# A change to a kernel

A Trainium2 kernel in Tile. Each change is traced through the code before it is run; then its result is given, and at the end why.

## The inputs

From the reference program:

~~~python
D_MODEL = 1024
BATCH = 1
SEQ = 256
DEPTH = 2
MIX_WIDTH = D_MODEL
GM_HEADS = 4
GM_WIDTH = MIX_WIDTH // 2
GM_HEAD_DIM = GM_WIDTH // GM_HEADS
GM_CHUNK = 128
GLA_HEADS = 4
GLA_WIDTH = MIX_WIDTH - GM_WIDTH
GLA_DV = GLA_WIDTH // GLA_HEADS
GLA_KEY_WIDTH = GLA_WIDTH // 2
GLA_DK = GLA_KEY_WIDTH // GLA_HEADS
GLA_GATE_RANK = 16
GLA_TAU = 16.0
GLA_CHUNK = 64
IN_COLS = 2 * GM_WIDTH + 2 * GLA_KEY_WIDTH + 2 * GLA_WIDTH + GLA_GATE_RANK
D_FF = 2816
N_EXPERTS = 8
TOP_K = 2
D_FF_EXPERT = 3584
N_DENSE = (DEPTH + 1) // 2
N_MOE = DEPTH // 2
LN_EPS = 1e-5
RMS_EPS = 1e-6
DEEPNORM_ALPHA = (2 * DEPTH) ** 0.25
DEEPNORM_BETA = (8 * DEPTH) ** -0.25
kernel_name = 'hybrid_gmlp_gla_deepnorm_moe'
_drawn_inputs = setup_inputs
def setup_inputs(seed: int = 0) -> dict:
    key = jax.random.key(seed)
    ks = jax.random.split(key, 22)
    nrm = jax.random.normal
    f32 = jnp.float32
    D = D_MODEL
    return {
        'x': nrm(ks[0], (BATCH, SEQ, D), f32),
        'w_in': nrm(ks[1], (DEPTH, D, IN_COLS), f32) * D ** -0.5,
        'gm_ws': nrm(ks[2], (DEPTH, GM_HEADS, GM_CHUNK, GM_CHUNK), f32) * GM_CHUNK ** -0.5,
        'gm_bs': 1.0 + 0.1 * nrm(ks[3], (DEPTH, GM_HEADS, GM_CHUNK), f32),
        'gm_ln_g': 1.0 + 0.1 * nrm(ks[4], (DEPTH, GM_WIDTH), f32),
        'gm_ln_b': 0.02 * nrm(ks[5], (DEPTH, GM_WIDTH), f32),
        'gla_wa2': nrm(ks[6], (DEPTH, GLA_GATE_RANK, GLA_KEY_WIDTH), f32) * GLA_GATE_RANK ** -0.5,
        'gla_ba': 0.1 * nrm(ks[7], (DEPTH, GLA_KEY_WIDTH), f32),
        'gla_norm_g': 1.0 + 0.1 * nrm(ks[8], (DEPTH, GLA_WIDTH), f32),
        'w_out': nrm(ks[9], (DEPTH, MIX_WIDTH, D), f32) * MIX_WIDTH ** -0.5 * DEEPNORM_BETA,
        'ln_mix_g': 1.0 + 0.1 * nrm(ks[10], (DEPTH, D), f32),
        'ln_mix_b': 0.02 * nrm(ks[11], (DEPTH, D), f32),
        'ffn_w_gate': nrm(ks[12], (N_DENSE, D, D_FF), f32) * D ** -0.5,
        'ffn_w_up': nrm(ks[13], (N_DENSE, D, D_FF), f32) * D ** -0.5,
        'ffn_w_down': nrm(ks[14], (N_DENSE, D_FF, D), f32) * D_FF ** -0.5 * DEEPNORM_BETA,
        'router_w': nrm(ks[15], (N_MOE, D, N_EXPERTS), f32) * D ** -0.5,
        'exp_w_gate': nrm(ks[16], (N_MOE, N_EXPERTS, D, D_FF_EXPERT), f32) * D ** -0.5,
        'exp_w_up': nrm(ks[17], (N_MOE, N_EXPERTS, D, D_FF_EXPERT), f32) * D ** -0.5,
        'exp_w_down': nrm(ks[18], (N_MOE, N_EXPERTS, D_FF_EXPERT, D), f32) * D_FF_EXPERT ** -0.5 * DEEPNORM_BETA,
        'ln_ffn_g': 1.0 + 0.1 * nrm(ks[19], (DEPTH, D), f32),
        'ln_ffn_b': 0.02 * nrm(ks[20], (DEPTH, D), f32),
    }
def setup_inputs(seed=0):
    import zlib
    import numpy as np
    out = dict(_drawn_inputs(seed))
    spreads = {}
    factors = {'gm_ln_b': 8.0, 'gla_ba': 5.099}
    for name, (base, spread) in spreads.items():
        noise = np.random.default_rng([zlib.crc32(name.encode()), seed]).standard_normal(out[name].shape)
        drawn = base * np.exp(spread * noise) if base else spread * noise
        out[name] = __import__('jax').numpy.asarray(drawn.astype(out[name].dtype))
    for name, factor in factors.items():
        out[name] = (out[name] * factor).astype(out[name].dtype)
    return out
~~~

## The kernel

This version passes the check below. Parts that the changes do not touch are left out, as marked.

~~~python
from contextlib import ExitStack
import concourse.bass as bass
import concourse.tile as tile
from concourse import mybir
from concourse.masks import make_identity
from concourse._compat import with_exitstack
F32 = mybir.dt.float32
F32R = mybir.dt.float32r
I32 = mybir.dt.int32
ET = mybir.EngineType
AF = mybir.ActivationFunctionType
ALU = mybir.AluOpType
AX = mybir.AxisListType
P = 128
D = 1024
KT = D // P
DEPTH = 2
H = 4
FF = 2816
FE = 3584
NE = 8
ALPHA = float((2 * DEPTH) ** 0.25)
LN_EPS = 1e-5
# ... lines 24 to 30 stand in the diff
HALF = 64
LEAD_E = 12
@with_exitstack
def trunk(ctx: ExitStack, tc: tile.TileContext, x, w_in, gm_ws, gm_bs, gm_ln_g, gm_ln_b, gla_wa2, gla_ba,
          gla_norm_g, w_out, ln_mix_g, ln_mix_b, ffn_g, ffn_u, ffn_d, router_w, exp_g, exp_u, exp_d,
          ln_ffn_g, ln_ffn_b, out):
    nc = tc.nc
    x = x[0]
    out = out[0]
    const = ctx.enter_context(tc.tile_pool(name="const", bufs=1))
    wt = ctx.enter_context(tc.tile_pool(name="wt", bufs=1))
    act = ctx.enter_context(tc.tile_pool(name="act", bufs=2))
    mix_only = ctx.enter_context(ExitStack())
    mix = mix_only.enter_context(tc.tile_pool(name="mix", bufs=1))
    ps_y = ctx.enter_context(tc.tile_pool(name="psy", bufs=4, space=bass.MemoryType.PSUM))
    ps_w = ctx.enter_context(tc.tile_pool(name="psw", bufs=4, space=bass.MemoryType.PSUM))
    def f4(name, dt=F32, shape=(P, D)):
        return act.tile(list(shape), dt, tag="f4", name=name, bufs=2)
    def s2(name, dt=F32, shape=(P, 512)):
        return act.tile(list(shape), dt, tag="s2", name=name, bufs=6)
    def s1(name, dt=F32, shape=(P, 256)):
        return mix.tile(list(shape), dt, tag="s1", name=name, bufs=7)
# ... lines 53 to 59 stand in the diff
        return ps_w.tile(list(shape), dt, tag="w", name=name)
    ctx.enter_context(tc.manual_schedule())
    xf = [f4(f"xin{tb}") for tb in range(2)]
    nc.sync.dma_start(xf[0], x[0:P, :])
    warm = const.tile([P, 1], F32, name="warm")
    nc.vector.memset(warm, 0.0)
    nc.scalar.activation(warm, warm, AF.Gelu)
    ident = const.tile([P, P], F32, name="ident")
    make_identity(nc, ident)
    tri = s2("tri")[:, 0:P]
    nc.gpsimd.memset(tri, 1.0 / TAU)
    nc.gpsimd.affine_select(tri, tri, pattern=[[1, P]], compare_op=ALU.is_ge, fill=0.0, base=0,
                            channel_multiplier=-1)
    nc.gpsimd.memset(tri[0:64, 64:128], 0.0)
    suf = s2("suf")[:, 0:P]
    nc.gpsimd.memset(suf, 1.0 / TAU)
    nc.gpsimd.affine_select(suf, suf, pattern=[[-1, P]], compare_op=ALU.is_ge, fill=0.0, base=-1,
                            channel_multiplier=1)
    nc.gpsimd.memset(suf[64:128, 0:64], 0.0)
    cmask = mix.tile([P, 2], F32, name="cmask")
# ... lines 80 to 82 left out
    tri_r = mix.tile([P, P], F32R, name="tri_r")
    nc.vector.tensor_copy(tri_r, tri)
    suf_r = mix.tile([P, P], F32R, name="suf_r")
    nc.vector.tensor_copy(suf_r, suf)
    cind_r = mix.tile([P, 2], F32R, name="cind_r")
# ... lines 88 to 93 left out
    for tb in range(2):
        t = mix.tile([P, 2, 2, P], F32, name=f"qbd{tb}")
        nc.gpsimd.memset(t, 0.0)
        qbd.append(t)
        t = mix.tile([P, H, P], F32, name=f"scT{tb}")
        nc.gpsimd.memset(t, 0.0)
        scT.append(t)
    idle = list(range(NS))
    room = [wt] * NS
    class Stream:
        def __init__(self):
            self.plan, self.index, self.parts, self.raw, self.held = [], {}, {}, {}, {}
# ... lines 106 to 111 left out
        def add(self, key, src, a, b, pieces=1, ticks=4, whole=False):
# ... lines 113 to 115 left out
            self.plan.append((src, a, b, pieces, self.at))
            self.at += ticks
        def cols(self, key, w, c0, n, pieces=(1, 1), ticks=None, whole=()):
            v = w[:, c0:c0 + n].rearrange("(k p) n -> p k n", p=P)
            kk = 2048 // n
            for u in range(KT // kk):
                self.add((*key, u), v[:, u * kk:u * kk + kk, :], kk, n, pieces[u] if kk > 2 else 1, ticks or kk,
                         u in whole)
        def rows(self, key, w, r0, ticks=4, pieces=1, order="(k p) n -> p k n"):
            self.add(key, w[r0:r0 + 256, :].rearrange(order, p=P), 2, D, pieces, ticks)
        def slot(self, name, dt, a, b):
            n = idle.pop(0)
            t = room[n].tile([P, 2048], dt, tag=f"w{n}", name=name)
            return t[:, 0:a * b].rearrange("p (a b) -> p a b", a=a), n
        def load(self):
            i = self.loaded
            src, a, b, pieces, _ = self.plan[i]
            self.raw[i] = r, _ = self.slot(f"r{i}", F32, a, b)
# ... lines 134 to 140 left out
        def converting(self):
# ... lines 142 to 145 left out
            r, slot = self.raw.pop(i)
            if i in self.whole:
                self.parts[i] = r, None
                self.held[i] = slot,
                self.split += 1
                return
            h, sh = self.slot(f"h{i}", F32R, a, b)
            l, sl = self.slot(f"l{i}", F32R, a, b)
# ... lines 154 to 157 left out
            idle.append(slot)
            self.parts[i] = h, l
            self.held[i] = sh, sl
            self.split += 1
        def pump(self, most=100, lead=None):
            lead = lead or self.lead
            while True:
                while self.loaded < len(self.plan) and (
                        len(idle) > 1 + max(0, self.freed + self.reserve - self.split)):
                    self.load()
                if not most or self.split >= min(self.cap, len(self.plan)) or len(idle) < 2:
# ... lines 169 to 178 left out
        def drop(self, key):
            i = self.index[key]
            if i not in self.whole:
                sh, sl = self.held[i]
                self.held[i] = sh,
                idle.append(sl)
        def free(self, key):
            assert self.index[key] == self.freed, (key, self.index[key], self.freed)
            self.parts.pop(self.freed)
            idle.extend(self.held.pop(self.freed))
            self.freed += 1
    W = Stream()
    class Task:
        def __init__(self, gen):
            self.gen, self.wait, self.over = gen, 0, False
            side.append(self)
            self.step()
        def step(self):
            try:
                self.wait = next(self.gen)
            except StopIteration:
                self.over = True
        def finish(self):
            while not self.over:
                self.step()
# ... lines 204 to 214 left out
    def mm3(ps, xh, xl, wh, wl, start, stop):
        nc.tensor.matmul(ps, xh, wh, start=start, stop=False)
        nc.tensor.matmul(ps, xh, wl, start=False, stop=False)
        nc.tensor.matmul(ps, xl, wh, start=False, stop=stop)
# ... lines 219 to 223 left out
    def load_gb(g, b, nm):
        r = []
        for v, n in ((g, "g"), (b, "b")):
            r.append([])
            for hf in range(2):
                t = s2(f"{n}{nm}{hf}")
                nc.gpsimd.dma_start(t, bcast(v[hf * 512:hf * 512 + 512], 512))
                r[-1].append(t)
        return r
    def rsqrt(dst, src, eps, n):
        nc.vector.tensor_scalar(dst, src, eps, None, op0=ALU.add)
        nc.gpsimd.tensor_tensor(dst, dst, mhalf[:, 0:n], op=ALU.pow)
    def norm(y, st, gt, bt, nm):
        mv = tiny(f"mv{nm}", 2)
        nc.vector.bn_aggr(mv, st)
        rs = tiny(f"rs{nm}", 1)
        rsqrt(rs, mv[:, 1:2], LN_EPS, 1)
        for hf in range(2):
# ... lines 242 to 250 stand in the diff
            for j in range(4):
                c = (hf * 4 + j) * P
                nc.tensor.transpose(tp[:, j, :], xf[tb][:, c:c + P], ident)
            split(xh[:, hf * 4:hf * 4 + 4, :], xl[:, hf * 4:hf * 4 + 4, :], tp)
            if hf == 0:
                yield 1
    def ln_T(py, tb, gb, nm, xT, lag, release):
        W.hold = True
        st = tiny(f"st{nm}{tb}", 12)
        for hf in range(2):
            s = slice(hf * 512, hf * 512 + 512)
            nc.vector.scalar_tensor_tensor(xf[tb][:, s], xf[tb][:, s], ALPHA, py[tb][hf], op0=ALU.mult, op1=ALU.add)
            nc.vector.bn_stats(st[:, hf * 6:hf * 6 + 6], xf[tb][:, s])
        norm(xf[tb], st, *gb, f"{nm}{tb}")
        if tb == 1:
            W.pump(1, 100)
# ... lines 267 to 271 left out
    def boundary(mm, py, gb, nm, xT, lead, release=True):
# ... lines 273 to 275 left out
        t0 = Task(ln_T(py, 0, gb, nm, xT, 9, False))
        mm(1)
        t0.finish()
        return Task(ln_T(py, 1, gb, nm, xT, 10, release))
    def products(keys, xT, n, nm, done, ready=None, paired=False):
        if paired:
            for i, key in enumerate(keys):
                ps = [psw(f"{nm}{i}{tb}") for tb in range(2)]
                for u in range(2):
                    wh, wl = W.get((*key, u))
                    for tb in range(2):
                        xh, xl = xT[tb]
                        for j in range(4):
                            k = 4 * u + j
                            mm3(ps[tb], xh[:, k, :], xl[:, k, :], wh[:, j, :], wl[:, j, :], k == 0, k == KT - 1)
# ... lines 291 to 293 left out
                    W.free((*key, u))
            return
        for tb in range(2):
            if tb == 1 and ready is not None:
                ready.finish()
            for i, key in enumerate(keys):
                p = psw(f"{nm}{i}{tb}")
                kk = 2048 // n
                for u in range(KT // kk):
                    wh, wl = W.get((*key, u))
                    xh, xl = xT[tb]
                    for j in range(kk):
                        k = u * kk + j
                        mm3(p[:, 0:n], xh[:, k, :], xl[:, k, :], wh[:, j, :], wl[:, j, :], k == 0, k == KT - 1)
                        tick()
                    if tb == 1:
                        W.free((*key, u))
                done(i, tb, p)
    def transposed_parts(sg, nm, kt):
# ... lines 313 to 320 stand in the diff
        wh, wl = W.get(key)
        for j in range(2):
            for hf in range(2):
                s = slice(hf * 512, hf * 512 + 512)
                mm3(py[hf], ck[:, j, :], cl[:, j, :], wh[:, j, s], wl[:, j, s], first and j == 0, last and j == 1)
            tick(2)
    was, wa2 = [], []
    def thin(ps, w2, xT_tb, n):
        xh, xl = xT_tb
        for k in range(KT):
            nc.tensor.matmul(ps, w2[:, k, :], xh[:, k, :], start=k == 0, stop=False)
            nc.tensor.matmul(ps[0:n, :], w2[:, k, 0:n], xl[:, k, :], start=False, stop=k == KT - 1)
    stage = mix.tile([P, P], F32, name="stage")
    nc.gpsimd.memset(stage, 0.0)
    cols = const.tile([P, H * DEPTH], F32, name="cols")
    def column_vectors():
        stp = psy("stp", (P, P))
        nc.tensor.transpose(stp, stage, ident)
        nc.vector.tensor_copy(cols, stp[:, 0:H * DEPTH])
    def bs_col(l, h):
        return cols[:, H * l + h:H * l + h + 1]
    def small_weights(l, queue, lag):
        t = s2(f"wa{l}", F32, (P, KT, 16))
        queue.dma_start(t, w_in[l, :, 2560:2576].rearrange("(k p) n -> p k n", p=P))
        t2 = mix.tile([33, 256], F32, tag="wa2", name=f"wa2_{l}")
# ... lines 346 to 348 left out
        w2 = mix.tile([P, KT, 32], F32R, tag="wa", name=f"wa{l}")
        yield lag
        split(w2[:, :, 0:16], w2[:, :, 16:32], t)
        was.append(w2)
        wa2.append(t2)
    rw = const.tile([P, KT, 2 * NE], F32R, name="rw")
    def router_weights():
        t = s2("rws", F32, (P, KT, NE))
        nc.gpsimd.dma_start(t, router_w[0].rearrange("(k p) n -> p k n", p=P))
        yield 40
        split(rw[:, :, 0:NE], rw[:, :, NE:2 * NE], t)
# ... lines 360 to 388 left out
    def mixer(l, xT, small, ready, nxT):
# ... lines 390 to 393 left out
        tasks = {}
        def gated(i, tb, p):
            if i == 0:
                tasks["gv", tb] = Task(gated_v(tb, p))
            else:
                tasks["gu", tb] = Task(gated_u(tb, p))
        def gated_v(tb, p):
            gv = s2(f"gv{l}{tb}")
            nc.scalar.activation(gv, p, AF.Gelu)
            st = tiny(f"gst{l}{tb}", 24)
            mv = tiny(f"gmv{l}{tb}", 8)
            rs = tiny(f"grs{l}{tb}", 4)
# ... lines 406 to 433 left out
        def gated_u(tb, p):
            gu = s2(f"gu{l}{tb}")
            nc.scalar.activation(gu, p, AF.Gelu)
            yield 1
            tasks["gv", tb].finish()
# ... lines 439 to 447 left out
        def attend(i, tb, p):
            if i == 0:
                pqk[tb] = p
            else:
                vs[tb] = s2(f"v{l}{tb}")
                nc.scalar.activation(vs[tb], p, AF.Copy)
        def attention():
            yield 5 if l else 14
            z = psy(f"z{l}", (P, 2, 256))
            for tb in range(2):
                if tb == 1:
                    yield 6
                    if ready is not None:
                        ready.finish()
# ... lines 462 to 468 left out
            e = s2(f"e{l}", F32, (P, 2, 256))
            lh = s2(f"lh{l}", F32R, (P, 2, 256))
            ll = s2(f"ll{l}", F32R, (P, 2, 256))
# ... lines 472 to 479 left out
            for tb in range(2):
# ... lines 481 to 489 left out
                ebs = s2(f"ebs{l}{tb}")
# ... lines 491 to 493 left out
                ebss.append(ebs)
                einvs.append(einv)
            dec = tiny(f"dec{l}", 8)
# ... lines 497 to 499 left out
            for tb in range(2):
# ... lines 501 to 503 left out
                kdm = s2(f"kdm{l}{tb}", F32, (P, 2, 256))
# ... lines 505 to 510 left out
                qks.append(ebs)
                kdms.append(kdm)
            for tb in range(2):
# ... lines 514 to 523 left out
                kTs.append(kT)
# ... lines 525 to 549 left out
            for tb in range(2):
# ... lines 551 to 561 left out
                sq = s2(f"sq{l}{tb}", F32, (P, H, P))
                nc.scalar.activation(sq, po, AF.Square)
                ms = tiny(f"ms{l}{tb}", 4)
# ... lines 565 to 567 left out
                on = sq
                for h in range(H):
                    nc.vector.scalar_tensor_tensor(on[:, h, :], po[:, h, :], ms[:, h:h + 1],
                                                   ngb[:, h * P:(h + 1) * P], op0=ALU.mult, op1=ALU.mult)
                ons[tb] = on
        def out_gate(i, tb, p):
            tasks["og", tb] = Task(gate_o(tb, p))
        def gate_o(tb, p):
            sg = s2(f"sg{l}{tb}")
            nc.scalar.activation(sg, p, AF.Silu)
            tasks["att"].finish()
            nc.vector.tensor_tensor(sg, ons[tb].rearrange("p a b -> p (a b)"), sg, op=ALU.mult)
            yield 5
            cat[tb][1] = transposed_parts(sg, f"b{l}{tb}", 4)
        tasks["att"] = Task(attention())
        products([("qk", l), ("v", l)], xT, 512, f"qv{l}", attend, ready, l == 0)
        W.lead = (9, 15)[l]
# ... lines 585 to 595 stand in the diff
            tasks["gu", tb].finish()
            if u >= 2:
                tasks["og", tb].finish()
            ch, cl = cat[tb][u // 2]
            s = slice(2 * (u % 2), 2 * (u % 2) + 2)
            row_mm(py[tb], ("wo", l, u), ch[:, s, :], cl[:, s, :], u == 0, u == 3)
            if tb == 1:
                W.free(("wo", l, u))
        out_mm(0, 0)
        out_mm(0, 1)
        return boundary(lambda tb: [out_mm(u, tb) for u in (1, 2, 3)], py, gb, f"m{l}", nxT,
                        18, l + 1 < DEPTH)
    def silu(p, nm, n=512):
        sg = s2(f"sg{nm}")
        nc.scalar.activation(sg[:, 0:n], p[:, 0:n], AF.Silu)
        return sg
    def times(sg, p, n=512):
        nc.vector.tensor_tensor(sg[:, 0:n], p[:, 0:n], sg[:, 0:n], op=ALU.mult)
# ... lines 614 to 625 left out
    def ffn(xT, ready, nxT, between):
        nu = FF // 256
        py = [[psy(f"fy{tb}{hf}") for hf in range(2)] for tb in range(2)]
        hT = {}
        def down(u, tb):
            if (u // 2, tb, 0) in hT:
                hT[u // 2, tb, 0].finish()
            ch, cl = hT[u // 2, tb]
            s = slice(2 * (u % 2), 2 * (u % 2) + 2)
            row_mm(py[tb], ("fd", u), ch[:, s, :], cl[:, s, :], u == 0, u == nu - 1)
            if tb == 1:
                W.free(("fd", u))
        for g, (c0, n) in enumerate(GROUPS):
            pgs = {}
            def finish(tb, pu, g=g, n=n):
                sg = silu(pgs[tb], f"f{g}{tb}", n)
                times(sg, pu, n)
                yield 4
                hT[g, tb] = transposed_parts(sg, f"f{g}{tb}", n // P)
            def done(i, tb, p):
                if i == 0:
                    pgs[tb] = p
                else:
                    hT[g, tb, 0] = Task(finish(tb, p))
# ... lines 650 to 659 left out
    def groups(e):
        n = [512, 1024, 1024, 1024]
        if e == NE - 1:
            n.reverse()
        return [(sum(n[:g]), n[g]) for g in range(len(n))]
    NG = len(groups(0))
# ... lines 666 to 672 left out
    def moe_plan():
        prev = None
        for e in range(NE):
# ... lines 676 to 686 left out
            W.rows(key, exp_d[0, e], groups(e)[g][0] + key[-1] * 256, pieces=pieces, order=PAIRS)
    def moe_constants():
        iota = const.tile([P, P], F32, name="iota")
        nc.gpsimd.iota(iota, pattern=[[1, P]], base=0, channel_multiplier=0, allow_small_or_imprecise_dtypes=True)
        pri = const.tile([P, NE], F32, name="pri")
        nc.gpsimd.iota(pri, pattern=[[-1, NE]], base=NE, channel_multiplier=0, allow_small_or_imprecise_dtypes=True)
        one = const.tile([P, 1], F32, name="one")
        nc.gpsimd.memset(one, 1.0)
        ecst = const.tile([P, 2], F32, name="ecst")
        nc.gpsimd.memset(ecst, 2.718281828459045)
        pair = const.tile([2 * NE, NE], F32, name="pair")
        nc.vector.tensor_tensor(pair, ident[0:2 * NE, 0:NE], ident[0:2 * NE, NE:2 * NE], op=ALU.add)
        powers = const.tile([P, NE], F32, name="powers")
        for e in range(NE):
            nc.gpsimd.memset(powers[:, e:e + 1], float(2 ** e))
        fold = const.tile([P, HALF], F32, name="fold")
        nc.vector.tensor_tensor(fold, ident[:, 0:HALF], ident[:, HALF:P], op=ALU.add)
# ... lines 704 to 709 stand in the diff
        def logits(tb):
            pl = psy(f"lg{tb}", (2 * NE, P))
            thin(pl, rw, xT[tb], NE)
            lT = s2(f"lT{tb}", F32, (2 * NE, P))
            nc.scalar.activation(lT, pl, AF.Copy)
            lTs.append(lT)
        def bc(t):
            return t.to_broadcast([P, 2, NE])
        pri_b = pri.unsqueeze(1).to_broadcast([P, 2, NE])
        def first_max(src, nm):
            m = const.tile([P, 2, 1], F32, name=f"m{nm}")
            nc.vector.tensor_reduce(m, src, axis=AX.X, op=ALU.max)
            q = const.tile([P, 2, NE], F32, name=f"q{nm}")
            nc.vector.tensor_tensor(q, src, bc(m), op=ALU.is_equal)
            nc.vector.tensor_tensor(q, q, pri_b, op=ALU.mult)
            r = const.tile([P, 2, 1], F32, name=f"r{nm}")
            nc.vector.tensor_reduce(r, q, axis=AX.X, op=ALU.max)
            nc.vector.tensor_tensor(q, q, bc(r), op=ALU.is_equal)
            return m, q
        total = const.tile([P, 2, 2], F32, name="total")
        sel = const.tile([P, 2, NE], F32, name="sel")
        rk = const.tile([P, 2, NE], F32, name="rk")
        gates = const.tile([P, 2, NE], F32, name="gates")
# ... lines 733 to 739 stand in the diff
            yield 8
            ready.finish()
            logits(1)
            yield 2
            for tb in range(2):
                nc.tensor.matmul(plt[:, tb, :], lTs[tb], pair, start=True, stop=True)
            nc.vector.tensor_copy(lg, plt)
            m1, oh1 = first_max(lg, "1")
            lg2 = const.tile([P, 2, NE], F32, name="lg2")
            nc.vector.scalar_tensor_tensor(lg2, oh1, -3.0e38, lg, op0=ALU.mult, op1=ALU.add)
            m2, oh2 = first_max(lg2, "2")
            nc.vector.tensor_tensor(sel, oh1, oh2, op=ALU.add)
            W.pump(1, 100)
            ut = s2("ut")[:, 0:P]
            nc.gpsimd.memset(ut, 1.0)
            nc.gpsimd.affine_select(ut, ut, pattern=[[1, P]], compare_op=ALU.is_ge, fill=0.0, base=-1,
                                    channel_multiplier=-1)
            yield 6
            pr = psy("pr", (P, 2, NE))
# ... lines 759 to 761 left out
            pc = psy("pc", (P, NE))
# ... lines 763 to 766 left out
            nc.vector.tensor_scalar(small, pc, HALF + 0.5, float(-HALF), op0=ALU.is_lt, op1=ALU.mult)
            bits = const.tile([P, NE], F32, name="bits")
            msum = const.tile([P, 1], F32, name="msum")
            nc.vector.scalar_tensor_tensor(bits, pc, HALF + 0.5, powers, op0=ALU.is_gt, op1=ALU.mult)
            nc.vector.tensor_reduce(msum, bits, axis=AX.X, op=ALU.add)
            nc.vector.tensor_copy(mask_i, msum)
            experts[0].one_hot()
            mask = nc.values_load(mask_i[0:1, 0:1], engines=[ET.PE, ET.Activation, ET.DVE], min_val=0,
                                  max_val=2 ** NE - 1)
            for e in range(NE):
                experts[e].wide = nc.snap(mask & 2 ** e)
            W.pump(1, 100)
            yield 1
            yield from experts[0].gather()
# ... lines 781 to 792 left out
            for tb in range(2):
# ... lines 794 to 796 left out
                nc.vector.tensor_scalar(acc[tb], xf[tb], ALPHA, None, op0=ALU.mult)
# ... lines 798 to 802 left out
        def pst(name, shape):
            if not tbanks:
                return psw(name, shape)
            tbanks.append(tbanks.pop(0))
            t = tbanks[-1]
            if len(shape) == 2:
                return t[:, 0:shape[1]]
            return t[:, 0:shape[1] * shape[2]].rearrange("p (a b) -> p a b", a=shape[1])
        class Expert:
            def __init__(self, nm, rank, gate, fewer=None):
                self.nm, self.rank, self.gate, self.fewer = nm, rank, gate, fewer
                self.wide = None
                self.hT = {}
            def cases(self, few, many):
                if self.wide is None:
                    many()
                    return
                with tc.If(self.wide > 0) as c:
                    many()
                with c.Else():
# ... lines 823 to 835 stand in the diff
                        nc.vector.tensor_scalar(self.twice[:, tb, :], slot, self.rank(tb), None, op0=ALU.is_equal)
            def parts(self, h, l, src):
                def few():
                    nc.scalar.activation(h[:, :, 0:HALF], src[:, :, 0:HALF], AF.Copy)
                    nc.vector.tensor_tensor(h[:, :, HALF:P], src[:, :, 0:HALF], h[:, :, 0:HALF].bitcast(F32),
                                            op=ALU.subtract)
                self.cases(few, lambda: split(h, l, src))
            def pick(self, p, src, columns=block_columns):
                for j in range(4):
                    for tb in range(2):
                        nc.tensor.matmul(p[:, j, :], columns(src[tb], j), self.oh[:, tb, :], start=tb == 0,
                                         stop=tb == 1)
            def gather_from_scratch(self):
                self.one_hot()
                yield 4
                yield from self.gather()
            def gather(self):
                nm = self.nm
                tp = pst(f"oht{nm}", (P, 2, P))
                for tb in range(2):
# ... lines 856 to 871 stand in the diff
                def run(ms):
                    for ps, x, w, stop in ms:
                        nc.tensor.matmul(ps, x, w, start=False, stop=stop, skip_group_check=True)
                self.cases(lambda: run(last), lambda: run([*rest, *last]))
            def product(self, units, n, nm):
                xh, xl = self.x
                nb = n // 512
                p = [psw(f"{nm}{b}") for b in range(nb)]
# ... lines 880 to 886 stand in the diff
                            s = slice(b * 512, b * 512 + 512)
                            tick()
                            if wl is None:
                                nc.tensor.matmul(p[b], self.xw[:, k, :], wh[:, j, s], start=k == 0, stop=False,
                                                 skip_group_check=True)
                                continue
                            nc.tensor.matmul(p[b], xh[:, k, :], wh[:, j, s], start=k == 0, stop=False,
                                             skip_group_check=True)
                            rest.append((p[b], xl[:, k, :], wh[:, j, s], False))
                            second = p[b], xh[:, k, :], wl[:, j, s], k == KT - 1
                            if k == KT - 1 or (u % 2, j, b) == (1, kk - 1, nb - 1):
# ... lines 898 to 904 stand in the diff
                        for free in held:
                            free()
                        held, rest, last = [], [], []
                return p
            def gated(self, pg, nm):
                t = [s2(f"sg{nm}{b}") for b in range(len(pg))]
                def all(f):
                    for o, i in zip(t, pg):
                        nc.scalar.activation(o, i, f)
                self.cases(lambda: all(AF.Copy), lambda: all(AF.Silu))
                return t
            def finish(self, g, sg, pu, lag=13):
                nm = f"e{self.nm}{g}"
                up = [s2(f"up{nm}{b}") for b in range(len(pu))]
                def copies():
                    for o, i in zip(up, pu):
                        nc.scalar.activation(o, i, AF.Copy)
                def products():
                    for o, i in zip(sg, pu):
                        times(o, i)
                self.cases(copies, products)
                self.hT[g] = []
                for b in range(len(pu)):
                    yield 4 if b else lag
                    self.hT[g].append(self.transposed(f"{nm}{b}", sg[b], up[b]))
# ... lines 930 to 938 stand in the diff
                            nc.tensor.matmul(tp[:, j, i * HALF:i * HALF + HALF], hidden_columns(t, j), fold,
                                             start=True, stop=True)
                    nc.scalar.activation(hid, tp[:, :, 0:HALF], AF.Silu)
                    nc.vector.tensor_tensor(hid, tp[:, :, HALF:P], hid, op=ALU.mult)
                    nc.vector.tensor_copy(ch[:, :, 0:HALF], hid)
                    nc.vector.tensor_tensor(ch[:, :, HALF:P], hid, ch[:, :, 0:HALF].bitcast(F32), op=ALU.subtract)
                def many():
                    for j in range(4):
                        nc.tensor.transpose(tp[:, j, :], hidden_columns(sg, j), ident)
                    split(ch, cl, tp)
                self.cases(few, many)
                return ch, cl
            def down(self, g, units, first, final):
                if first:
                    self.y = ybanks
                held, rest, last = [], ([], []), []
                for u, ((wh, wl), free, drop) in enumerate(units):
                    held.append(free)
                    ch, cl = self.hT[g][u // 2]
                    ending = final and u == 2 * len(self.hT[g]) - 1
                    for n in range(4):
# ... lines 960 to 963 left out
                        tick()
                        nc.tensor.matmul(y, ch[:, k, :], wh[:, j, s], start=first and u + j == 0, stop=False,
                                         skip_group_check=True)
                        rest[hf].append((y, cl[:, k, :], wh[:, j, s], False))
                        if (u % 2, n) == (1, 3) or ending and n == 1:
                            last = [(y, ch[:, k, :], wl[:, j, s], ending)]
                            self.last_passes(rest[hf] if ending else rest[0] + rest[1], last)
                        else:
                            nc.tensor.matmul(y, ch[:, k, :], wl[:, j, s], start=False, stop=False,
                                             skip_group_check=True)
                    if u % 2 == 0:
                        drop()
                    else:
                        for free in held:
                            free()
                        held, rest = [], ([], [])
# ... lines 980 to 987 stand in the diff
                for hf in range(2):
                    yh, yl = yp[hf]
                    s = slice(hf * 512, hf * 512 + 512)
                    for tb in range(2):
                        p = pst(f"sc{self.nm}{hf}{tb}", (P, 512))
                        nc.tensor.matmul(p, self.pt[:, tb, :], yh, start=True, stop=False)
                        nc.tensor.matmul(p, self.pt[:, tb, :], yl, start=False, stop=True)
                        sums = {"accum_out": total[:, tb, hf:hf + 1]} if self is experts[-1] else {}
                        nc.vector.scalar_tensor_tensor(acc[tb][:, s], p, self.gate(tb), acc[tb][:, s],
                                                       op0=ALU.mult, op1=ALU.add, **sums)
                    yield 2
        def stream(keys):
            for key in keys:
                yield W.get(key), lambda key=key: W.free(key), lambda key=key: W.drop(key)
        experts = [Expert(str(e), lambda tb, e=e: rk[:, tb, e:e + 1], lambda tb, e=e: gates[:, tb, e:e + 1],
                          small[:, e:e + 1]) for e in range(NE)]
        pgs = {}
        first = [None, None]
        tasks = {}
        def first_done(i, tb, p):
            if i == 0:
                pgs[tb] = p
                return
            first[tb] = silu(pgs[tb], f"e0_{tb}")
            times(first[tb], p)
        W.reserve = NQ
        tasks["route"] = Task(routing())
# ... lines 1015 to 1020 stand in the diff
        def first_hidden():
# ... lines 1022 to 1029 stand in the diff
            experts[e].down(g, stream(down_units(e, g)), g == 0, g == NG - 1)
        prev = 0, 0
        hidden_tasks = {}
        for e, ex in enumerate(experts):
            for g, (c0, n) in enumerate(groups(e)):
                if (e, g) == (0, 0):
                    continue
                if g == 0:
                    tasks["gather", e].finish()
                if (e, g) == (NE // 2, 1):
                    most = nc.values_load(cnt_i[0:1, 0:1], min_val=0, max_val=2 * P)
                sg = ex.gated(ex.product(stream(gate_units(e, g)), n, f"eg{e}{g}"), f"e{e}{g}")
                if (e, g) == (0, 1):
                    hidden_tasks[0, 0] = Task(first_hidden())
                last = (e, g) == (NE - 1, NG - 1)
# ... lines 1045 to 1051 stand in the diff
                down(*prev)
                if prev[1] == NG - 1:
                    Task(experts[prev[0]].scatter())
# ... lines 1055 to 1061 stand in the diff
        hidden_tasks[prev].finish()
        down(*prev)
        Task(experts[prev[0]].scatter()).finish()
        with tc.If(most > P):
            num = const.tile([P, 1], F32, name="num")
            nc.vector.memset(num, 0.0)
            eid = const.tile([P, NE], F32, name="eid")
            nc.vector.tensor_scalar(eid, pri, -1.0, float(NE), op0=ALU.mult, op1=ALU.add)
            with tc.For_i(0, NE) as ei:
                mine = tiny("mine", NE)
                nc.vector.tensor_scalar(mine, eid, num, None, op0=ALU.is_equal)
                rg = tiny("rg", 4)
                for i, t in enumerate((rk, gates)):
                    for tb in range(2):
                        pick = tiny(f"pick{i}{tb}", NE)
                        nc.vector.tensor_tensor(pick, t[:, tb, :], mine, op=ALU.mult)
                        nc.vector.tensor_reduce(rg[:, i * 2 + tb:i * 2 + tb + 1], pick, axis=AX.X, op=ALU.add)
# ... lines 1079 to 1082 left out
                def units(plan):
                    own = Stream()
                    plan(own)
                    for key in list(own.index):
                        yield own.get(key), lambda key=key: own.free(key), lambda key=key: own.drop(key)
# ... lines 1088 to 1091 left out
                ex = Expert("z", lambda tb: rg[:, tb:tb + 1], lambda tb: rg[:, 2 + tb:3 + tb])
                Task(ex.gather_from_scratch()).finish()
                for g in range(FE // 512):
                    sg = ex.gated(ex.product(cols_of(exp_g, g), 512, f"egz{g}"), f"ez{g}")
                    pu = ex.product(cols_of(exp_u, g), 512, f"euz{g}")
                    Task(ex.finish(g, sg, pu)).finish()
                    ex.down(g, rows_of(g), g == 0, g == FE // 512 - 1)
                Task(ex.scatter()).finish()
            for tb in range(2):
                nc.vector.tensor_reduce(total[:, tb, :], acc[tb].rearrange("p (h n) -> p h n", h=2), axis=AX.X,
                                        op=ALU.add)
        mean, var, ssq = tiny("mean", 2), tiny("var", 2), tiny("ssq", 4).rearrange("p (t h) -> p t h", t=2)
        nc.vector.tensor_tensor(mean, total[:, :, 0], total[:, :, 1], op=ALU.add)
        nc.vector.tensor_scalar(mean, mean, -1.0 / D, None, op0=ALU.mult)
        def centre(tb, hf):
            s = slice(hf * 512, hf * 512 + 512)
            nc.scalar.activation(sq[:, tb, s], acc[tb][:, s], AF.Square, bias=mean[:, tb:tb + 1],
                                 accum_out=ssq[:, tb, hf:hf + 1])
            nc.vector.scalar_tensor_tensor(y[:, tb, s], acc[tb][:, s], mean[:, tb:tb + 1], gb[:, 0, s],
                                           op0=ALU.add, op1=ALU.mult)
        def spread(tb):
            v = var[:, tb:tb + 1]
            nc.vector.tensor_tensor(v, ssq[:, tb, 0:1], ssq[:, tb, 1:2], op=ALU.add)
            nc.vector.tensor_scalar(v, v, 1.0 / D, LN_EPS, op0=ALU.mult, op1=ALU.add)
            nc.gpsimd.tensor_tensor(v, v, mhalf[:, 0:1], op=ALU.pow)
        for tb, hf in ((0, 0), (0, 1), (1, 0)):
# ... lines 1118 to 1120 left out
        for tb in range(2):
# ... lines 1122 to 1140 left out
    for l in range(DEPTH):
# ... lines 1142 to 1162 left out
    Task(rest_of_x())
# ... lines 1164 to 1166 left out
    def small_of_1():
        small.append(mixer_small(1, nc.gpsimd))
    small = []
    ready = ffn(xT, ready, nxT, {0: lambda: Task(small_weights(1, nc.gpsimd, 40)), 1: lambda: Task(router_weights()),
# ... lines 1171 to 1178 left out
def kernel(**inputs):
# ... lines 1180 to 1184 left out
    for name in _INS:
        a = np.ascontiguousarray(inputs[name])
        arrays[f"in_{name}"] = a
        args.append(nc.dram_tensor(f"in_{name}", a.shape, mybir.dt.from_np(a.dtype), kind="ExternalInput").ap())
    args.append(nc.dram_tensor("out_0", (1, 256, D), F32, kind="ExternalOutput").ap())
# ... lines 1190 to 1193 left out
~~~

## The check

Each version is built for the chip and then run in the instruction-level simulator with its race detector on. The run must end, and the outputs must be finite and agree with the reference within bounds. A version can fail by a data race, a semaphore race, a deadlock, NaN or inf, wrong values, a read of memory that it has not written, or a refusal by the build. The simulator fills memory that was never written with NaN and refuses most reads of bytes that still belong to an earlier tile. Tile gives a tile its slot at its first write; tiles of one tag take their slots in the order in which the code first writes them, while other ready work may be reordered; a deadlock over slots is found when the kernel is built.

## Change 1, to the kernel above

~~~diff
--- before.py
+++ after.py
@@ -24,7 +24,7 @@
 RMS_EPS = 1e-6
 TAU = 16.0
 NS = 16
-NX = 2
+NX = 4
 NR = 6
 NQ = 3
 NC = 5
@@ -53,7 +53,7 @@
     def m2(name, shape=(P, 512)):
         return mix.tile(list(shape), F32, tag="m2", name=name, bufs=5)
     def tiny(name, n, dt=F32):
-        return act.tile([P, n], dt, tag="tiny", name=name, bufs=10, padded_shape=[P, 32])
+        return act.tile([P, n], dt, tag="tiny", name=name, bufs=7, padded_shape=[P, 32])
     def psy(name, shape=(P, 512), dt=F32):
         return ps_y.tile(list(shape), dt, tag="y", name=name)
     def psw(name, shape=(P, 512), dt=F32):
@@ -242,9 +242,13 @@
             s = slice(hf * 512, hf * 512 + 512)
             nc.vector.scalar_tensor_tensor(y[:, s], y[:, s], mv[:, 0:1], gt[hf], op0=ALU.subtract, op1=ALU.mult)
             nc.vector.scalar_tensor_tensor(y[:, s], y[:, s], rs, bt[hf], op0=ALU.mult, op1=ALU.add)
+    def x_parts(nm):
+        return [act.tile([P, KT, P], F32R, tag=f"x{i}", name=f"x{i}{nm}", bufs=1) for i in "hl"]
+    def slot_parts(nm):
+        t = wt.tile([P, 2048], F32R, tag=f"w{NS + NX}", name=f"x{nm}").rearrange("p (i k n) -> p i k n", i=2, k=KT)
+        return t[:, 0], t[:, 1]
     def to_T(tb, nm, xT):
-        xh = act.tile([P, KT, P], F32R, tag="xh", name=f"xh{nm}{tb}")
-        xl = act.tile([P, KT, P], F32R, tag="xl", name=f"xl{nm}{tb}")
+        xh, xl = x_parts(f"{nm}{tb}") if tb == 0 else slot_parts(f"{nm}{tb}")
         xT[tb] = xh, xl
         for hf in range(2):
             tp = psw(f"tp{nm}{tb}{hf}", (P, 4, P))
@@ -313,8 +317,8 @@
         tp = psw(f"th{nm}", (P, 4, P))
         for j in range(kt):
             nc.tensor.transpose(tp[:, j, :], sg[:, j * P:(j + 1) * P], ident)
-        ch = act.tile([P, 4, P], F32R, tag="ch", name=f"ch{nm}", bufs=4)
-        cl = act.tile([P, 4, P], F32R, tag="cl", name=f"cl{nm}", bufs=4)
+        ch = mix.tile([P, 4, P], F32R, tag="ch", name=f"ch{nm}", bufs=4)
+        cl = mix.tile([P, 4, P], F32R, tag="cl", name=f"cl{nm}", bufs=4)
         split(ch[:, 0:kt, :], cl[:, 0:kt, :], tp[:, 0:kt, :])
         return ch, cl
     def row_mm(py, key, ck, cl, first, last):
@@ -585,11 +589,6 @@
         products([("gv", l), ("gu", l)], xT, 512, f"gm{l}", gated)
         W.lead = 12
         products([("og", l)], xT, 512, f"og{l}", out_gate)
-        if l == DEPTH - 1:
-            mix_only.close()
-            more = ctx.enter_context(tc.tile_pool(name="more", bufs=1))
-            room.extend([more] * NX)
-            idle.extend(range(NS, NS + NX))
         gb = load_gb(ln_mix_g[l], ln_mix_b[l], f"mix{l}")
         py = [[psy(f"wo{l}{tb}{hf}") for hf in range(2)] for tb in range(2)]
         def out_mm(u, tb):
@@ -704,6 +703,10 @@
         return iota, pri, one.to_broadcast([P, P]), ecst, pair, fold, powers
     def moe(xT, ready, consts):
         iota, pri, ones, ecst, pair, fold, powers = consts
+        mix_only.close()
+        more = ctx.enter_context(tc.tile_pool(name="more", bufs=1))
+        room.extend([more] * NX + [wt])
+        idle.extend(range(NS, NS + NX))
         lg = const.tile([P, 2, NE], F32, name="lg")
         plt = psy("plt", (P, 2, NE))
         lTs = []
@@ -733,7 +736,9 @@
         cnt_i = const.tile([P, 1], I32, name="cnt_i")
         mask_i = const.tile([P, 1], I32, name="mask_i")
         small = const.tile([P, NE], F32, name="small")
-        acc = [room[-1].tile([P, D], F32, name=f"acc{tb}") for tb in range(2)]
+        acc = [more.tile([P, D], F32, name=f"acc{tb}") for tb in range(2)]
+        def hidden_parts(nm):
+            return [more.tile([P, 4, P], F32R, tag=t, name=f"{t}{nm}", bufs=2) for t in ("ch", "cl")]
         def routing():
             yield 2
             logits(0)
@@ -823,13 +828,14 @@
                     few()
             def one_hot(self):
                 nm = self.nm
-                self.oh = act.tile([P, 2, P], F32, tag="oh", name=f"oh{nm}", bufs=1)
+                if self.fewer is not None:
+                    slot = s2(f"slot{nm}")[:, 0:P]
+                self.oh = s2(f"oh{nm}", F32, (P, 2, P))
                 self.twice = self.oh
                 for tb in range(2):
                     nc.vector.tensor_scalar(self.oh[:, tb, :], iota, self.rank(tb), None, op0=ALU.is_equal)
                 if self.fewer is not None:
                     self.twice = s2(f"oh2{nm}", F32, (P, 2, P))
-                    slot = s2(f"slot{nm}")[:, 0:P]
                     nc.vector.tensor_scalar(slot, iota, HALF - 0.5, self.fewer, op0=ALU.is_ge, op1=ALU.mult)
                     nc.vector.tensor_tensor(slot, slot, iota, op=ALU.add)
                     for tb in range(2):
@@ -856,16 +862,14 @@
                     nc.tensor.transpose(tp[:, tb, :], self.twice[:, tb, :], ident)
                 self.pt = act.tile([P, 2, P], F32R, tag="pt", name=f"pt{nm}")
                 nc.scalar.activation(self.pt, tp, AF.Copy)
-                xh = act.tile([P, KT, P], F32R, tag="xh", name=f"exh{nm}")
-                xl = act.tile([P, KT, P], F32R, tag="xl", name=f"exl{nm}")
-                self.x = xh, xl
+                self.x = xh, xl = x_parts(f"e{nm}")
                 for hf in range(2):
                     p = pst(f"gx{nm}{hf}", (P, 4, P))
                     self.pick(p, [xf[tb][:, hf * 512:hf * 512 + 512] for tb in range(2)])
                     self.parts(xh[:, hf * 4:hf * 4 + 4, :], xl[:, hf * 4:hf * 4 + 4, :], p)
                     if hf == 0:
                         if self.wide is not None:
-                            self.xw = room[-1].tile([P, 4, P], F32, tag="xw", name=f"xw{nm}", bufs=2)
+                            self.xw = more.tile([P, 4, P], F32, tag="xw", name=f"xw{nm}", bufs=1)
                             nc.scalar.activation(self.xw, p, AF.Copy)
                         yield 2
             def last_passes(self, rest, last):
@@ -880,7 +884,8 @@
                 kk = 2048 // n
                 held, rest, last = [], [], []
                 for u, ((wh, wl), free, drop) in enumerate(units):
-                    held.append(free)
+                    if wl is not None:
+                        held.append(free)
                     for j in range(kk):
                         k = kk * u + j
                         for b in range(nb):
@@ -898,7 +903,9 @@
                                 last.append(second)
                             else:
                                 nc.tensor.matmul(*second[0:3], start=False, stop=False, skip_group_check=True)
-                    if u % 2 == 0:
+                    if wl is None:
+                        free()
+                    elif u % 2 == 0:
                         drop()
                     if u % 2 and (nb > 1 or u == 1):
                         self.last_passes(rest, last)
@@ -930,9 +937,8 @@
                 W.cap = len(W.plan)
             def transposed(self, nm, sg, up):
                 tp = pst(f"th{nm}", (P, 4, P))
-                ch = act.tile([P, 4, P], F32R, tag="ch", name=f"ch{nm}", bufs=4)
-                cl = act.tile([P, 4, P], F32R, tag="cl", name=f"cl{nm}", bufs=4)
-                hid = room[-1].tile([P, 4, HALF], F32, tag="hid", name=f"hid{nm}", bufs=2)
+                ch, cl = hidden_parts(nm)
+                hid = sg[:, 0:4 * HALF].rearrange("p (a b) -> p a b", a=4)
                 def few():
                     for i, t in enumerate((sg, up)):
                         for j in range(4):
@@ -980,8 +986,8 @@
             def scatter(self):
                 yp = []
                 for hf in range(2):
-                    yh = act.tile([P, 512], F32R, tag="ch", name=f"yh{self.nm}{hf}", bufs=4)
-                    yl = act.tile([P, 512], F32R, tag="cl", name=f"yl{self.nm}{hf}", bufs=4)
+                    yh = s2(f"yh{self.nm}{hf}", F32R)
+                    yl = s2(f"yl{self.nm}{hf}", F32R)
                     split(yh, yl, self.y[hf])
                     yp.append((yh, yl))
                 yield 3
@@ -1015,6 +1021,7 @@
         products([("eg", 0, 0), ("eu", 0, 0)], xT, 512, "e0", first_done, ready)
         while W.hold:
             tasks["route"].step()
+        idle.append(NS + NX)
         W.lead, W.reserve = LEAD_E, NC
         for i, t in enumerate((ybanks, ybanks, tbanks, tbanks)):
             t.append(psy(f"bank{i}"))
@@ -1022,8 +1029,7 @@
             yield 4
             p = pst("gh", (P, 4, P))
             experts[0].pick(p, first, hidden_columns)
-            ch = act.tile([P, 4, P], F32R, tag="ch", name="che0f", bufs=4)
-            cl = act.tile([P, 4, P], F32R, tag="cl", name="cle0f", bufs=4)
+            ch, cl = hidden_parts("e0f")
             experts[0].parts(ch, cl, p)
             experts[0].hT[0] = [(ch, cl)]
         def down(e, g):
@@ -1045,7 +1051,9 @@
                 if last:
                     W.cap = W.index[up_units(e, g)[-1]] + 2
                 pu = ex.product(stream(up_units(e, g)), n, f"eu{e}{g}")
-                task = Task(ex.finish(g, sg, pu, 3 if last else 13))
+                task = Task(ex.finish(g, sg, pu, 9 if last else 13))
+                if g == NG - 1 and e + 1 < NE:
+                    tasks["gather", e + 1] = Task(experts[e + 1].gather())
                 W.cap = len(W.plan) - 2 if last else len(W.plan)
                 if prev in hidden_tasks:
                     hidden_tasks[prev].finish()
@@ -1055,7 +1063,7 @@
                 prev = e, g
                 hidden_tasks[e, g] = task
                 if g == NG - 2 and e + 1 < NE:
-                    tasks["gather", e + 1] = Task(experts[e + 1].gather_from_scratch())
+                    experts[e + 1].one_hot()
         gb, y, sq = [W.slot(nm, F32, 2, D)[0] for nm in ("gb", "y", "sq")]
         for i, v in enumerate((ln_ffn_g[1], ln_ffn_b[1])):
             nc.sync.dma_start(gb[:, i, :], bcast(v, D))
~~~

### Trace

1. Hunks, in order.
- `NX` 2→4; `tiny` bufs 10→7.
- `x_parts`: tags `xh`/`xl`, one buffer each. `slot_parts`: tag `w20` in `wt`. `to_T` uses them for tb 0 and 1.
- `transposed_parts`: `ch`/`cl` move from `act` to `mix`.
- Closing `mix` and opening `more` moves from `mixer(1)` to the start of `moe`; `room` gains four `more` and one `wt`.
- `acc` and `hidden_parts` (`ch`/`cl`, bufs 2) come from `more`.
- `one_hot`: `slot` is named earlier; `oh` goes to tag `s2`.
- `gather`: `x_parts`; `xw` bufs 2→1.
- `product`: a `whole` unit is freed at once.
- `transposed`: `hid` becomes a view of `sg`. `scatter`: `yh`/`yl` go to `s2`.
- Slot 20 joins `idle` after the first products; `first_hidden` uses `hidden_parts`.
- The last lag goes 3→9; `gather` starts at group NG-1 and `one_hot` at NG-2.

2. Space, in bytes per partition.
- `act` before: f4 8192, s2 12288, tiny 1280, xh/xl 16384, ch/cl 16384, oh 1024, pt 2048 = 57600. After: 8192+12288+896+8192+2048 = 31616, a fall of 25984.
- `wt`: 16×8192 = 131072, then 17×8192 = 139264.
- `more` before: 16384+8192+4096+2048 = 30720. After: 32768+8192+2048+8192 = 51200.
- The MoE phase is 222080 plus `const`, against 219392 plus `const`: 2688 more. The mixer phase changes by 16384+8192−25984, so it falls.
- The Trainium skill gives 224 KiB active (229376) and about 208 KiB after the descriptor scratch. The passing sum already exceeds 208 KiB, so this build's scratch must be smaller; its setting is not printed. The visible `const` tiles are about 3 KiB, giving about 225 KB against 229376. No refusal can be shown, though the margin is thin.

3. Does `xh` with one buffer get overwritten before its readers are issued? In `mixer` and `ffn` the next `to_T` comes out of `boundary`, after the products. In `moe`, `products` reads `xT[0]` only in its tb=0 pass, 2 keys × 8 ticks = 16. Routing yields 2, 8, 2, 6 and 1 before `gather`, about tick 19, after that pass; `logits(0)` is earlier. For later experts `Task(experts[e + 1].gather())` follows the up product of group 3, the last reader of `self.x`, and the gate product before it, the last reader of `xw`. One buffer each suffices in code order.

4. Slot 20. `slot_parts` writes tag `w20` in `wt`. `room.extend([more] * NX + [wt])` makes `room[20]` that same pool, and `idle.append(NS + NX)` follows the products and the routing loop, so the last readers of `xT[1]` are already in the code. Names and indices 16..20 agree.

5. Pool closing. After `mixer(1)` returns, the pending task is `ln_T` for tb=1, which calls `to_T` through `psw`, `slot_parts` and `tiny`. `transposed_parts` is called only in `mixer` and `ffn`; `gate_o` and attention finish before `mixer` returns. No printed `mix` user follows the close.

6. `hidden_parts` has two pairs. Does a third pair's first write wait on a later reader? `down` on a 1024 group has 4 units × 4 ticks. Pair 0 serves u=0,1, ticks 1–8, with its last passes after tick 8. The current group's task transposes b=0 at tick 13 (u=3), so pair 0's slot is free. b=1 comes at tick 17, but `down` ends at 16, so it falls in the next product and pair 1 is free. The final expert's last group is 512 wide with lag 9: the ninth tick is u=2, n=0, after pair 0's last pass. The old lag 3 would have blocked; 9 clears it. The body of `tick` is left out; a count one early would hit u=1, n=3, before the last passes.

7. `s2` has six slots. Middle trip (e,2): at `one_hot`, after 16 ticks, `sg1` and `up1` remain; with `slot`, `oh` and `twice` that is 5. In (e,3) `slot` is dead; `oh`, `twice`, two `sg` and two `up` make 6, then `gather` reads `twice` and `oh`. No seventh tile is needed before those reads.

8. `scatter` takes four `s2` tiles at once. For e≤6 at g=0 the group is 512 wide, its hidden task ends at tick 13, so 4 are live. At (7,0) the group is 1024 wide: `sg1` and `up1` are still live after the 16 ticks of `down(6,3)`, and 4 new tiles make 6 of 6. Slots come from a free pool, so this fits exactly; under strict rotation `yl1` would land on the live `sg1`. Slots are given at first write from those released, so no cycle follows.

9. Expert 0: `oh` also serves `first_hidden`. At (0,1) the live tiles are `first[0]`, `first[1]`, `oh`, `sg0`, `sg1`: 5. `first_hidden` then runs 4 ticks into the up product, before `up` is written. Lines 781–792 are left out.

10. `hid` as a view of `sg`. In `few` the matmuls read `sg` and `up` into `tp`; then Silu writes `hid`, and the VectorE product has one PSUM input (`tp`) and one SBUF. Tile orders the write after the matmul reads of the same tile, and `sg` has no reader afterwards. In `many`, `hid` is unused. Shape 4×64 = 256 of 512 columns.

11. `whole` units: `free` asserts plan order. `self.xw` holds k 0–3 only, so whole units are u=0, or u=0,1 at n=1024; freeing u=0 first, then u=1, keeps order unless only u=1 were whole. That `whole` argument is left out. `rest` and `last` never hold whole entries, because of `continue`, so nothing deferred reads the freed slot.

12. `tiny` at 7: the printed users at once are three from one `gated_v` task, plus `dec` and one or two of `ms`; a `boundary` needs three. `mean`, `var`, `ssq` come last, and each `pick` dies at its reduce. Seven covers what is printed.

13. PSUM: `gather` and `transposed` still take `tbanks` through `pst`; order between tasks changes, but each bank is one tile with tracked accesses. `pt` has two buffers: expert e's is read by `scatter` after e+1's is written, so two are live.

14. Forecast: no certain fault. The riskiest new accesses are the four `s2` tiles of `scatter` at (7,0), six of six, closed by the free-pool assignment and by `sg0`/`up0` being released at tick 13. The lag of 9, the placement of `gather` and the 13-tick lag all match the reduced buffer counts. The remaining risks are a slot deadlock in unseen lines and the SBUF total. A pass is expected.

Verdict before the run: it passes the check (chance of passing: 71 in 100).

### Result

The version passed the check. It also gave the right result on a Trainium2 chip.

## Why change 1 passed

A near version deadlocked:

~~~text
DeadlockException: Deadlock detected!
Tile che730_11528 (needed by I-11530, BassTileConditionalBlock from kernel.py::825) is waiting for a slot of tag 'ch' of pool 'more' (bufs=2); all of that tag's slots are held by che720_11390, che721_11434.
If the tiles on a line above must be live at the same time, raise bufs= for their tag or give some of them another tag.
  line 1198, in kernel: with tile.TileContext(nc) as tc:
~~~

From that version to this one:

~~~diff
--- before.py
+++ after.py
@@ -939,5 +939,5 @@
                 tp = pst(f"th{nm}", (P, 4, P))
                 ch, cl = hidden_parts(nm)
-                hid = cl[:, :, 0:HALF].bitcast(F32)
+                hid = sg[:, 0:4 * HALF].rearrange("p (a b) -> p a b", a=4)
                 def few():
                     for i, t in enumerate((sg, up)):
@@ -1052,5 +1052,5 @@
                     W.cap = W.index[up_units(e, g)[-1]] + 2
                 pu = ex.product(stream(up_units(e, g)), n, f"eu{e}{g}")
-                task = Task(ex.finish(g, sg, pu, 3 if last else 13))
+                task = Task(ex.finish(g, sg, pu, 9 if last else 13))
                 if g == NG - 1 and e + 1 < NE:
                     tasks["gather", e + 1] = Task(experts[e + 1].gather())
~~~

Change 1 cuts the hidden parts from `bufs=4` in `act` to `bufs=2` in `more`, so the last group of expert 7 is the tight place. `n.reverse()` makes its groups 1024, 1024, 1024, 512. While `down(7, 2)` runs, both slots hold che720 and che721, and the task of group 3 must write che730.

`down` calls `tick()` before each of its four `n` steps. Units 0 and 1 read pair 0 on ticks 1 to 8, and its last passes follow tick 8. Tick 9 is `u` = 2, `n` = 0. With `9 if last else 13`, che730 is written after every read of che720 has been issued.

In the near version `3 if last else 13` places the conditional block of `transposed` at tick 3, `u` = 0, `n` = 2. That block contains TensorE work and waits for a `ch` slot, while the later matmuls that would release che720 stand behind it on TensorE. The message names exactly these tiles. The old kernel also had lag 3, but its four buffers left room.

The rule comes from the code and the message: where `tc.manual_schedule()` fixes the order on the engines and all of a tag's slots are held, the last reader of the slot that is to come free must be issued before the block that needs the slot, if that reader is on an engine that the block uses. The near version gave no program, so nothing reached a chip.

The trace in hindsight. The forecast was right. Step 6 decided it: it ran the sixteen ticks of `down`, placed tick 9 at `u` = 2, `n` = 0, and stated that lag 3 would have blocked, which the message confirms. Step 14 ranked the `s2` tiles of `scatter` as riskiest, yet also listed the lag of 9.

Steps 2, 6, 9 and 11 rested partly on left-out lines or settings: the scratch size, the body of `tick`, part of routing, and `whole`. The pass settles that the SBUF total fits, that seven `tiny` and six `s2` slots suffice, and that the unseen lines add no slot cycle.

To carry over. When a tag's buffers are cut, recount for the narrowest and last group the tick at which a delayed task first writes a new tile, and check that the last reader of the slot it needs is issued earlier on the same engine.
